# A change to a kernel

A Trainium2 kernel in Tile. Each change is traced through the code before it is run; then its result is given, and at the end why.

## The inputs

From the reference program:

~~~python
D_MODEL = 1024
BATCH = 1
SEQ = 256
DEPTH = 2
HEAD_DIM = 64
A_HEADS = 8
B_HEADS = 8
M_HEADS = 4
M_HEAD_DIM = 128
BRANCH_WIDTH = 512
N_BRANCH = 3
MOBA_BLOCK = 256
MOBA_TOPK = 3
IDX_HEADS = 8
IDX_DIM = 64
IDX_TOPK_MAX = 256
N_MEM = 256
ROPE_THETA = 500000.0
ROT_FRACTION = 4
Q_BLOCK = 128
RMS_EPS = 1e-6
IN_WIDTHS = (
    BRANCH_WIDTH, BRANCH_WIDTH, BRANCH_WIDTH, BRANCH_WIDTH,
    BRANCH_WIDTH, BRANCH_WIDTH, BRANCH_WIDTH, BRANCH_WIDTH,
    IDX_HEADS * IDX_DIM, IDX_DIM, IDX_HEADS,
    BRANCH_WIDTH, BRANCH_WIDTH,
    N_BRANCH * D_MODEL,
)
IN_COLS = sum(IN_WIDTHS)
GLA_HEADS = 4
GLA_WIDTH = GLA_HEADS * HEAD_DIM
GLA_GATE_RANK = 16
GLA_TAU = 16.0
GLA_CHUNK = 64
RWKV_HEADS = 4
RWKV_WIDTH = RWKV_HEADS * HEAD_DIM
RWKV_DECAY_RANK = 64
RWKV_ICLR_RANK = 64
RWKV_VRES_RANK = 32
RWKV_GATE_RANK = 160
RWKV_GN_EPS = 64e-5
NSA_HEADS = 8
NSA_KV_HEADS = 2
NSA_WIDTH = NSA_HEADS * HEAD_DIM
NSA_KV_WIDTH = NSA_KV_HEADS * HEAD_DIM
NSA_CMP_BLOCK = 32
def setup_inputs(seed=0):
    out = dict(first_inputs(seed))
    for name, value in second_inputs(seed + 1).items():
        if name != "x":
            out[name + "_2"] = value
    return out
def setup_inputs(seed=0):
    import zlib
    import numpy as np
    out = dict(_drawn_inputs(seed))
    spreads = {}
    factors = {'norm_g': 3.803,
     'mem_norm_g': 8.0,
     'final_g': 2.699,
     'gla_w_a2_2': 3.524,
     'gla_b_a_2': 8.0,
     'gla_ln_w_2': 7.358,
     'gla_ln_b_2': 8.0,
     'rwkv_mu_vres_2': 3.957,
     'rwkv_w2_2': 8.0,
     'rwkv_a0_2': 8.0,
     'rwkv_v0_2': 8.0,
     'rwkv_k_k_2': 40.163,
     'rwkv_k_a_2': 6.683,
     'rwkv_ln_w_2': 8.0,
     'rwkv_ln_b_2': 33.752,
     'nsa_pos_k_2': 64.0,
     'nsa_pos_v_2': 47.053}
    for name, (base, spread) in spreads.items():
        noise = np.random.default_rng([zlib.crc32(name.encode()), seed]).standard_normal(out[name].shape)
        drawn = base * np.exp(spread * noise) if base else spread * noise
        out[name] = jnp.asarray(drawn.astype(out[name].dtype))
    for name, factor in factors.items():
        out[name] = (out[name] * factor).astype(out[name].dtype)
    return out
~~~

## The kernel

This version passes the check below. Parts that the changes do not touch are left out, as marked.

~~~python
from contextlib import ExitStack, contextmanager
import numpy as np
import concourse.bass as bass
import concourse.tile as tile
from concourse import mybir
F32 = mybir.dt.float32
F32R = mybir.dt.float32r
BF16 = mybir.dt.bfloat16
AF = mybir.ActivationFunctionType
ALU = mybir.AluOpType
AX = mybir.AxisListType
PSUM = bass.MemoryType.PSUM
NEG = -1e30
S = 256
D = 1024
DEPTH = 2
FFN = 2816
W1 = [512] * 8 + [512, 64, 8, 512, 512, 3072]
O1 = np.concatenate([[0], np.cumsum(W1)]).tolist()
(A_Q, A_K, A_V, A_G, B_Q, B_K, B_V, B_G, I_Q, I_K, I_W, M_Q, M_G, MIX) = range(14)
def _lay(w):
    k, c = w.shape
    return w.reshape(k // 128, 128, c).transpose(1, 0, 2).reshape(128, -1)
def stream_plan():
    plan = []
    def proj(tag, get, k, cols):
        for u in range(0, k, 512):
            n = min(512, k - u)
            plan.append((f"{tag}.{u // 512}", n // 128 * cols,
                         lambda i, get=get, u=u, n=n: _lay(get(i)[u:u + n])))
    for l in range(DEPTH):
        def win(a, b, l=l):
            return lambda i: i["w_in"][l][:, a:b]
        for h, (a, b) in enumerate(((O1[I_W], O1[I_W + 1]), (O1[I_K], O1[I_K + 1]))):
            proj(f"iq{l}.{h}", lambda i, l=l, h=h, a=a, b=b: np.concatenate(
                [i["w_in"][l][:, O1[I_Q] + 256 * h:O1[I_Q] + 256 * h + 256], i["w_in"][l][:, a:b]], 1), D, 256 + b - a)
        for nm, s in (("bq", B_Q), ("bk", B_K), ("bv", B_V), ("bg", B_G), ("aq", A_Q), ("ak", A_K), ("av", A_V),
                      ("ag", A_G), ("mq", M_Q), ("mg", M_G)):
            proj(f"{nm}{l}", win(O1[s], O1[s] + 512), D, 512)
        proj(f"mk{l}", lambda i, l=l: i["w_mem_kv"][l][:, :512], D, 512)
        proj(f"mv{l}", lambda i, l=l: i["w_mem_kv"][l][:, 512:], D, 512)
        for g in range(2):
            for b in range(3):
                o = O1[MIX] + 1024 * b + 512 * g
                proj(f"mix{l}.{b}.{g}", win(o, o + 512), D, 512)
            for b in range(3):
                proj(f"br{l}.{b}.{g}", lambda i, l=l, b=b, g=g: i["w_branch"][l][b][:, 512 * g:512 * g + 512],
                     512, 512)
        for u in range(4):
            plan.append((f"wo{l}.{u}", 2048, lambda i, l=l, u=u: _lay(i["w_out"][l][256 * u:256 * u + 256])))
    gla, rw, nsa = 0, 1040, 2096
    for l in range(DEPTH):
        def cols(*rs, l=l):
            return lambda i: np.concatenate([i["w_in_2"][l][:, a:b] for a, b in rs], 1)
        def tail(i, l=l):
            w = i["w_in_2"][l]
            vres = i["w_in_vres_2"][l - 1] if l else np.zeros((D, 32), np.float32)
            return np.concatenate([w[:, rw + 1024:rw + 1056], vres, w[:, 1024:1040]], 1)
        proj(f"r1{l}", cols((rw, rw + 512)), D, 512)
        proj(f"r2{l}", cols((rw + 512, rw + 1024)), D, 512)
        proj(f"r3{l}", tail, D, 80)
        proj(f"g1{l}", cols((0, 512)), D, 512)
        proj(f"g2{l}", cols((512, 1024)), D, 512)
        qcols = [(nsa + 64 * h, nsa + 64 * h + 64) for h in HEADS]
        proj(f"n1{l}", cols(*qcols), D, 512)
        kv = lambda k: (nsa + 512 + 128 * k, nsa + 640 + 128 * k)
        proj(f"n2{l}", cols(kv(0), kv(2), kv(4), kv(1)), D, 512)
        def n3(i, l=l, kv=kv):
            w = i["w_in_2"][l]
            g = w[:, nsa + 1280:nsa + 1304].reshape(D, 8, 3)[:, HEADS].transpose(0, 2, 1).reshape(D, 24)
            return np.concatenate([w[:, slice(*kv(3))], w[:, slice(*kv(5))], g], 1)
        proj(f"n3{l}", n3, D, 280)
        for nm in ("k", "v"):
            for u in range(4):
                plan.append((f"c{nm}{l}.{u}", 1024,
                             lambda i, l=l, nm=nm, u=u: _lay(i[f"nsa_w{nm}1_2"][l][512 * u:512 * u + 512])))
        def wo(i, l=l):
            w = i["w_out_2"][l]
            return np.concatenate([w[:512]] + [w[512 + 64 * h:576 + 64 * h] for h in HEADS], 0)
        for u in range(4):
            plan.append((f"wo2{l}.{u}", 2048, lambda i, u=u, wo=wo: _lay(wo(i)[256 * u:256 * u + 256])))
        for j in range(11):
            proj(f"gu{l}.{j}", lambda i, l=l, j=j: np.concatenate(
                [i[n][l][:, 256 * j:256 * j + 256] for n in ("ffn_w_gate_2", "ffn_w_up_2")], 1), D, 512)
            plan.append((f"dn{l}.{j}", 2048, lambda i, l=l, j=j: _lay(i["ffn_w_down_2"][l][256 * j:256 * j + 256])))
    return plan
HEADS = [0, 4, 1, 5, 2, 6, 3, 7]
PLAN = stream_plan()
OFF = {}
_o = 0
for _n, _c, _f in PLAN:
    OFF[_n] = (_o, _c)
    _o += 128 * _c
STREAM = _o
def consts():
    c = {}
    pos = np.arange(S, dtype=np.float32)[:, None]
    inv = (np.float32(500000.0) ** (-np.arange(8, dtype=np.float32) / np.float32(8))).astype(np.float32)
    ang = pos * inv[None]
    cos, sin = np.cos(ang), np.sin(ang)
    r1 = np.concatenate([cos, cos, -sin, sin], 1)
    c["rope1"] = r1.reshape(2, 128, 32).transpose(1, 0, 2).reshape(128, 64)
    c["ident"] = np.eye(128)
    k = np.arange(128)
    half = 32
    inv = (np.float32(10000.0) ** (-np.arange(half, dtype=np.float32) / np.float32(half))).astype(np.float32)
    ang = pos * inv[None]
    cos, sin = np.cos(ang), np.sin(ang)
    r2 = np.concatenate([cos, cos, -sin, sin], 1)
    c["rope2"] = r2.reshape(2, 128, 128).transpose(1, 0, 2).reshape(128, 256)
    i, j = np.arange(128)[:, None], np.arange(128)[None, :]
    c["mstrict"] = np.concatenate([i < j, i <= j], 1)
    def lvl(m):
        return (i // (2 * m) == j // (2 * m)) & (i % (2 * m) >= m) & (j % (2 * m) < m)
    c["minv"] = np.concatenate([lvl(1) | (i == j)] + [lvl(m) for m in (2, 4, 8, 16, 32)], 1)
    c["mgla"] = np.concatenate([lvl(m).T for m in (1, 2, 4, 8, 16, 32, 64)], 1)
    c["ones64"] = i // 64 == j // 64
    cb = 16 * np.arange(15)[None] + 31
    ok = np.concatenate([(cb <= np.arange(128)[:, None] + 128 * t).astype(np.float32) for t in range(2)], 1)
    c["cmpok"] = ok
    c["cmpneg"] = np.where(ok > 0, 0.0, NEG)
    c["causal"] = np.where(k[None, :] <= k[:, None], 0.0, 1.0)
    return {n: np.ascontiguousarray(v.astype(np.float32)) for n, v in c.items()}
CONST = consts()
class Kern:
    def __init__(self, ctx, tc, ap):
        self.tc, self.nc, self.ap = tc, tc.nc, ap
        pool = lambda n, b, **k: ctx.enter_context(tc.tile_pool(name=n, bufs=b, **k))
        self.cp = pool("const", 1)
        self.wh = pool("whi", 4)
        self.wl = pool("wlo", 4)
        self.wr = pool("raw", 2)
        self.sm = pool("small", 4)
        self.pp, self.pr, self.pa, self.pg = (pool(n, b, space=PSUM) for n, b in (("pp", 2), ("pr", 2), ("pa", 3), ("pg", 1)))
        self.turn = 0
        nc = self.nc
        self.x = []
        for tt in range(2):
            t = self.cp.tile([128, D], F32, name=f"x{tt}")
            nc.sync.dma_start(t, ap["x"][0, 128 * tt:128 * tt + 128, :])
            self.x.append(t)
        self.c = {}
        self.load_consts(self.cp, ("ident", "rope1"))
        self.ident = self.c["ident"]
        self.identb = self.cp.tile([128, 128], BF16, name="identb")
        nc.vector.tensor_copy(self.identb, self.ident)
        self.negb = self.cp.tile([128, 128], BF16, name="negb")
        nc.vector.tensor_scalar(self.negb, self.ident, NEG, None, op0=ALU.mult)
        self.causb = self.cp.tile([128, 128], BF16, name="causb")
        self.load_cast("causal", self.causb)
        self.mhalf = self.cp.tile([128, 16], F32, name="mhalf")
        nc.vector.memset(self.mhalf, -0.5)
        self.one = self.cp.tile([128, 1], F32, name="one")
        nc.vector.memset(self.one, 1.0)
        self.ln10 = self.cp.tile([128, 1], F32, name="ln10")
        nc.vector.memset(self.ln10, float(10 * np.log(2.0)))
    def load_consts(self, pool, names):
        for n in names:
            t = pool.tile(list(CONST[n].shape), mybir.dt.from_np(CONST[n].dtype), name="c_" + n)
            self.nc.scalar.dma_start(t, self.ap["c_" + n])
            self.c[n] = t
    def load_cast(self, n, dst):
        w = CONST[n].shape[1]
        t = self.wr.tile([128, 1024], F32, name="raw")[:, :w]
        self.nc.scalar.dma_start(t, self.ap["c_" + n])
        self.nc.vector.tensor_copy(dst, t)
    @contextmanager
    def block(self, bufs):
        self.bufs = bufs
        with ExitStack() as ctx:
            pool = lambda n, b, **k: ctx.enter_context(self.tc.tile_pool(name=n, bufs=b, **k))
            self.act = pool("act", 1)
            yield
    def u(self, name, *shape, dt=F32):
        tag = TAGS.get(name, name)
        if tag in BUFS0:
            return self.cp.tile([128] + list(shape or (512,)), dt, name=name, tag=tag, bufs=BUFS0[tag])
        return self.act.tile([128] + list(shape or (512,)), dt, name=name, tag=tag, bufs=self.bufs.get(tag, 1))
    def c3(self, name):
        return self.u(name, 2, 256)
    def bank(self, pool, *shape):
        return pool.tile([128] + list(shape or (512,)), F32, name="ps", tag="ps")
    def ps(self, *shape):
        return self.bank(self.pa, *shape)
    def psg(self, *shape):
        return self.bank(self.pg, *shape)
    def psr(self, *shape):
        return self.bank(self.pr, *shape)
    def accs(self):
        return [[self.bank(p) for p in (self.pp, self.pr)] for tt in range(2)]
    def tt_(self, out, a, b, op):
        self.nc.vector.tensor_tensor(out=out, in0=a, in1=b, op=op)
    def stt(self, out, a, s, b, op0, op1, **k):
        self.nc.vector.scalar_tensor_tensor(out, a, s, b, op0=op0, op1=op1, **k)
    def unit(self, name, piece=1024, tag=None):
        nc = self.nc
        off, n = OFF[name]
        src = self.ap["stream"][off:off + 128 * n].rearrange("(p n) -> p n", p=128)
        parts = []
        piece = 512 if tag else piece
        for a in range(0, n, piece):
            b = min(n, a + piece)
            if tag:
                hi, lo = (self.act.tile([128, 512], F32R, name=w, tag=tag, bufs=self.bufs[tag]) for w in ("xhi", "xlo"))
            else:
                hi, lo = self.wh.tile([128, 1024], F32R, name="whi"), self.wl.tile([128, 1024], F32R, name="wlo")
            raw = self.wr.tile([128, 1024], F32, name="raw")[:, :b - a]
            nc.sync.dma_start(raw, src[:, a:b])
            nc.scalar.copy(hi[:, :b - a], raw)
            self.tt_(lo[:, :b - a], raw, hi[:, :b - a].bitcast(F32), ALU.subtract)
            parts.append((hi, lo))
        def cols(a, n):
            h, l = parts[a // piece]
            a %= piece
            return h[:, a:a + n], l[:, a:a + n]
        return cols
    def mm3(self, out, a, b, start, stop):
        mm = self.nc.tensor.matmul
        mm(out, a[0], b[0], start=start, stop=False)
        mm(out, a[0], b[1], start=False, stop=False)
        mm(out, a[1], b[0], start=False, stop=stop)
    def next_pool(self):
        self.turn ^= 1
        return (self.pr, self.pp)[self.turn]
    def proj_tok(self, xT, tag, cols, done, pool, skew=False, then=None, hold=()):
        args = [(tag, cols, done, pool)] + ([then] if then else [])
        ps, ws = [], []
        for i, (tag, cols, _, pool) in enumerate(args):
            ps.append([self.bank(p) for p in (pool if isinstance(pool, tuple) else (pool, pool))])
            ws.append([self.unit(f"{tag}.{u}", 1024 // cols * cols, hold[u] if i and u < len(hold) else None) for u in range(2)])
        order = [(0, kc, tt) for kc in range(8) for tt in range(2)]
        m = 4 * len(hold)
        if skew:
            order = [(i, kc, tt) for tt in range(2) for i in range(len(args)) for kc in range(m if i else 8)]
        order += [(1, kc, tt) for kc in range(m, 8) for tt in range(2) if then]
        for i, kc, tt in order:
            _, cols, done, _ = args[i]
            self.mm3(ps[i][tt][:, :cols], xT.tok(kc, tt), ws[i][kc // 4](kc % 4 * cols, cols), kc == 0, kc == 7)
            if kc == 7:
                done(tt, ps[i][tt])
    def proj_feat(self, tag, xT, done, pool, kch=8):
        ps = [self.bank(p, 2, 256) for p in (pool if isinstance(pool, tuple) else (pool, pool))]
        ws = [self.unit(f"{tag}.{u}") for u in range(kch // 4)]
        for kc in range(kch):
            for c in range(4):
                self.mm3(ps[c // 2][:, c % 2, :], ws[kc // 4](kc % 4 * 512 + 128 * c, 128), xT.both(kc),
                         kc == 0 and c % 2 == 0, kc == kch - 1 and c % 2 == 1)
        for p in range(2):
            done(p, ps[p])
    def out_proj(self, tags, parts, ps, ws, first=0, n=None, skew=0):
        n = n or len(tags)
        def go(i, w, tt):
            h, lo = parts[i]
            sl = slice(128 * tt, 128 * tt + 128)
            for kk in range(2):
                for cg in range(2):
                    self.mm3(ps[tt][cg], (h[:, kk, sl], lo[:, kk, sl]), w(1024 * kk + 512 * cg, 512),
                             first + i + kk == 0, first + i == n - 1 and kk == 1)
        w = [ws[i] if i in ws else self.unit(t) for i, t in enumerate(tags)]
        m = len(tags) - skew
        order = [(i, tt) for i in range(m) for tt in range(2)] + [(i, tt) for tt in range(2) for i in range(m, len(tags))]
        for i, tt in order:
            go(i, w[i], tt)
    def split(self, src, h, l, scale=1.0):
        nc = self.nc
        if scale == 1.0:
            nc.scalar.copy(h, src)
            self.tt_(l, src, h.bitcast(F32), ALU.subtract)
        else:
            nc.scalar.activation(h, src, AF.Copy, scale=scale)
            self.stt(l, src, scale, h.bitcast(F32), ALU.mult, ALU.subtract)
    def transposed(self, ps, srcs):
        pt = ps(4, 128)
        for j, s in enumerate(srcs):
            self.nc.tensor.transpose(pt[:, j], s, self.ident)
        return pt[:, :len(srcs)]
    def transp(self, src, dst, tt):
        pt = self.transposed(self.psg, [src[:, 128 * j:128 * j + 128] for j in range(4)])
        self.nc.scalar.copy(dst[:, :, 128 * tt:128 * tt + 128], pt)
    def bcast(self, ap_row):
        t = [self.u("row") for cg in range(2)]
        for cg in range(2):
            self.nc.scalar.dma_start(t[cg], ap_row[512 * cg:512 * cg + 512].partition_broadcast(128))
        return t
    def rms(self, xs, g, xT, ps=None, out=None):
        nc = self.nc
        for tt in range(2):
            x = xs[tt]
            ss = self.sm.tile([128, 2], F32, name="ss")
            o = out[tt] if out is not None else self.u("xn", D)
            for cg in range(2):
                cs = slice(512 * cg, 512 * cg + 512)
                if ps is not None:
                    self.tt_(x[:, cs], ps[tt][cg], x[:, cs], ALU.add)
                nc.scalar.activation(xT.h[cg][:, :, 128 * tt:128 * tt + 128], x[:, cs].rearrange("p (c s) -> p c s", c=4), AF.Square,
                                     accum_out=ss[:, cg:cg + 1])
            ms = self.sm.tile([128, 2], F32, name="ms")
            self.tt_(ms[:, 0:1], ss[:, 0:1], ss[:, 1:2], ALU.add)
            nc.vector.tensor_scalar(ms[:, 1:2], ms[:, 0:1], 1.0 / D, 1e-6, op0=ALU.mult, op1=ALU.add)
            rs = self.sm.tile([128, 1], F32, name="rs")
            nc.gpsimd.tensor_tensor(out=rs, in0=ms[:, 1:2], in1=self.mhalf[:, 0:1], op=ALU.pow)
            for cg in range(2):
                cs = slice(512 * cg, 512 * cg + 512)
                self.stt(o[:, cs], x[:, cs], rs, g[cg], ALU.mult, ALU.mult)
                if xT is not None:
                    xT.put(o[:, cs], cg, tt)
    def deep_norm(self, x, ps, w, b, xT=None, out=None):
        nc = self.nc
        for tt in range(2):
            t = [self.u("dn") for cg in range(2)]
            st = self.sm.tile([128, 2, 6], F32, name="dn_s")
            for cg in range(2):
                cs = slice(512 * cg, 512 * cg + 512)
                self.stt(t[cg], x[tt][:, cs], ALPHA, ps[tt][cg], ALU.mult, ALU.add)
                nc.vector.bn_stats(out=st[:, cg], in_=t[cg])
            mv = self.sm.tile([128, 4], F32, name="dn_m")
            nc.vector.bn_aggr(out=mv[:, 0:2], in_=st.rearrange("p a b -> p (a b)"))
            nc.vector.tensor_scalar(mv[:, 2:3], mv[:, 1:2], 1e-5, None, op0=ALU.add)
            nc.gpsimd.tensor_tensor(out=mv[:, 3:4], in0=mv[:, 2:3], in1=self.mhalf[:, 0:1], op=ALU.pow)
            for cg in range(2):
                self.stt(t[cg], t[cg], mv[:, 0:1], w[cg], ALU.subtract, ALU.mult)
            for cg in range(2):
                cs = slice(512 * cg, 512 * cg + 512)
                self.stt(x[tt][:, cs], t[cg], mv[:, 3:4], b[cg], ALU.mult, ALU.add)
                if xT is not None:
                    xT.put(x[tt][:, cs], cg, tt)
                if out is not None:
                    nc.sync.dma_start(out[0, 128 * tt:128 * tt + 128, cs], x[tt][:, cs])
    def rope1(self, tt, ps, nh, dst):
        tab = self.c["rope1"][:, 32 * tt:32 * tt + 32]
        p3 = ps[:, :64 * nh].rearrange("p (h d) -> p h d", d=64)
        d3 = dst.rearrange("p (h d) -> p h d", d=64)
        self.nc.scalar.copy(d3[:, :, 16:], p3[:, :, 16:])
        t1 = self.u("ro1", 8, 16)[:, :nh]
        t2 = self.u("ro2", 8, 16)[:, :nh]
        bc = lambda a, n: tab[:, None, a:a + n].to_broadcast([128, nh, n])
        self.tt_(t1, p3[:, :, :16], bc(0, 16), ALU.mult)
        self.tt_(t2[:, :, 0:8], p3[:, :, 8:16], bc(16, 8), ALU.mult)
        self.tt_(t2[:, :, 8:16], p3[:, :, 0:8], bc(24, 8), ALU.mult)
        self.tt_(d3[:, :, :16], t1, t2, ALU.add)
    def rope_proj(self, tag, hT, name, skew=False):
        dst = self.u(name, 4, 256)
        def done(tt, ps):
            q = self.u("rq")
            self.rope1(tt, ps, 8, q)
            self.transp(q, dst, tt)
        self.proj_tok(hT, tag, 512, done, self.next_pool(), skew)
        return dst
    def tok_proj(self, wtag, xT, name, done=None):
        dst = [self.u(name) for tt in range(2)]
        def d(tt, ps):
            if done is None:
                self.nc.scalar.copy(dst[tt], ps)
            else:
                done(dst[tt], ps)
        self.proj_tok(xT, wtag, 512, d, self.next_pool())
        return dst
    def silu2(self, dst, ps):
        t = self.u("tg")
        self.nc.scalar.activation(t, ps, AF.Tanh, scale=0.5)
        self.stt(dst, t, 1.0, ps, ALU.add, ALU.mult)
    def softmax_pv(self, sv, heads, nk, scale, vt, o, ocol, den, first, last):
        nc = self.nc
        nh = len(heads)
        mx = self.sm.tile([128, 4], F32, name="mx")
        nc.vector.tensor_reduce(out=mx[:, :nh], in_=sv, axis=AX.X, op=ALU.max)
        nb = self.sm.tile([128, 4], F32, name="nb")
# ... lines 368 to 401 left out
    def gate_out(self, o, den, g2, nh, ysT, tt):
        rd = self.sm.tile([128, 8], F32, name="rd")
        self.nc.vector.reciprocal(rd[:, :nh], den[:, :nh])
        y = self.u("yb")
        d = 512 // nh
        self.tt_(y.rearrange("p (h d) -> p h d", h=nh), o.rearrange("p (h d) -> p h d", h=nh),
                 rd[:, :nh, None].to_broadcast([128, nh, d]), ALU.mult)
        self.tt_(y, y, g2, ALU.mult)
        ysT.put(y, 0, tt, 0.5)
    def index_mask(self, iqT, ikT, wi, tt):
# ... lines 412 to 439 left out
        m8 = self.sm.tile([128, 8], F32, name="m8")
# ... lines 441 to 457 left out
        def proj():
            mk = self.u("mk", 4, 256)
            self.proj_feat(f"mk{l}", mT, lambda p, ps: nc.scalar.copy(mk[:, 2 * p:2 * p + 2, :], ps), self.next_pool())
            return mk, self.tok_proj(f"mv{l}", mT, "mv")
        return proj
    def attend(self, qT, kT, v, g2, ysT, masks):
        for tt in range(2):
            o = self.ps()
            den = self.sm.tile([128, 8], F32, name="den")
            self.causal_attn(qT[:, :, 128 * tt:128 * tt + 128], lambda pr, h, n: kT[pr, h // 2, :n], lambda k, h: v[k][:, 64 * h:64 * h + 64],
                             tt, o, den, masks and masks[tt])
            self.gate_out(o, den, g2[tt], 8, ysT, tt)
    def attend_mem(self, mq, mk, mv, g2, ysT):
        for tt in range(2):
            o = self.ps()
            den = self.sm.tile([128, 8], F32, name="den")
            for hp in range(2):
                s3 = self.ps(2, 256)
                for i in range(2):
                    h = 2 * hp + i
                    self.nc.tensor.matmul(s3[:, i], mq[:, h, 128 * tt:128 * tt + 128], mk[:, h, :], start=i == 0, stop=i == 1)
                self.softmax_pv(s3, [2 * hp, 2 * hp + 1], 2, 128 ** -0.5, lambda k, h: mv[k][:, 128 * h:128 * h + 128],
                                o, lambda h: slice(128 * h, 128 * h + 128), den, hp == 0, hp == 1)
            self.gate_out(o, den, g2[tt], 4, ysT, tt)
    def block1_layer(self, l, hT, mem):
# ... lines 483 to 485 left out
        ikT = self.act.tile([128, 256], F32, name="ikT")
        wi = [self.sm.tile([128, 8], F32, name="wi") for tt in range(2)]
# ... lines 488 to 506 left out
        def branch(n, masks):
            qT = self.rope_proj(f"{n}q{l}", hT, "qT")
            kT = self.rope_proj(f"{n}k{l}", hT, "kT")
            v = self.tok_proj(f"{n}v{l}", hT, "v")
            g2 = self.tok_proj(f"{n}g{l}", hT, "g", self.silu2)
            y = Feat(self, 4, "ys")
            self.attend(qT, kT, v, g2, y, masks)
            return y
# ... lines 515 to 530 left out
                def up(p, ps, gi=gi, b=b):
                    t = gts[gi][p]
                    self.stt(t, t, 1.0, ps, ALU.add, ALU.mult)
                    i = 2 * gi + p
                    if b:
                        self.tt_(acc[i], acc[i], t, ALU.add)
                    else:
                        acc[i] = t
# ... lines 539 to 547 left out
    def shifted(self, ps, mu, nu, out, np_=128):
        for c, o in enumerate(out):
            p = ps[:np_, c]
            self.nc.scalar.activation(o, p, AF.Copy, scale=nu[:, c:c + 1])
            self.stt(o[:, 1:256], p[:, 0:255], mu[:, c:c + 1], o[:, 1:256], ALU.mult, ALU.add)
    def rwkv_inputs(self, l, xT, P, hp):
        R = {n: self.c3("r_" + n) for n in "rkv"}
        wg = self.c3("r_wg")
        wa, g0 = wg[:, 0], wg[:, 1]
        tl = self.act.tile([128, 256], F32, name="r_tail")
        outs = {(1, 0): R["r"], (1, 1): R["k"], (2, 0): R["v"], (2, 1): wg}
        def done(g):
            def f(p, ps):
                m = 4 * (g - 1) + 2 * p
                self.shifted(ps, P[:, P_MU + m:P_MU + m + 2], hp[:, 10 + m:12 + m], [outs[g, p][:, 0], outs[g, p][:, 1]])
            return f
# ... lines 564 to 571 left out
    def low_rank(self, psum, P, off, r0, r1, rhs):
        ps = psum(2, 256)
        for c in range(2):
            self.nc.tensor.matmul(ps[:, c], P[r0:r1, off + 128 * c:off + 128 * c + 128], rhs[r0:r1], start=c == 0, stop=c == 1)
        return ps
    def tanh_half(self, ps, hb):
        t = self.c3("th")
        for c in range(2):
            self.nc.scalar.activation(t[:, c], ps[:, c], AF.Tanh, bias=hb[:, c:c + 1], scale=0.5)
        return t
    def head_norm(self, o, eps, wb, name):
        nc = self.nc
        h8 = lambda a: a.rearrange("p t (h d) -> p (t h) d", d=64)
        sm = self.sm.tile([128, 4, 8], F32, name="hn")
# ... lines 586 to 599 left out
    def rwkv(self, l, R, wa, g0, tl, P, hp, rows, out):
# ... lines 601 to 613 left out
        ref = self.sm.tile([128, 2, 2], F32, name="r_ref")
# ... lines 615 to 624 left out
        G = self.sm.tile([128, 2], F32, name="r_G")
# ... lines 626 to 650 left out
        AR = [self.c3("r_AR") for _ in range(2)]
# ... lines 652 to 673 left out
        bs = self.sm.tile([128, 8], F32, name="r_bs")
# ... lines 675 to 681 left out
        def products(tt, nm, st):
            for j in range(2):
                pr = slice(64 * j, 64 * j + 64)
                ps = self.psr(2, 2, 128)
                for c in range(2):
                    mm(ps[:, c], st[pr, c, 128 * tt:128 * tt + 128], ar4[tt][pr, :, c, :], start=c == 0, stop=c == 1)
                m = self.u("r_M", 2, 2, 128)
                self.tt_(m, ps, mst, ALU.mult)
                M[tt][nm, j] = m
# ... lines 691 to 713 left out
        for q in range(1, 6):
            X = []
# ... lines 716 to 751 left out
        for tt in both:
            n = 64 * (tt + 1)
            WU = self.u("r_WU", 4, 128)
# ... lines 755 to 767 left out
        tiles = [(TM[tt], M[tt], WUs[tt], V[tt]) for tt in both]
# ... lines 769 to 779 left out
        Z = self.act.tile([128, 2, 2, 64], F32, name="r_Z")
# ... lines 781 to 796 left out
        for tt in range(2):
            tm, M, WU, V = tiles[tt]
            if tt:
# ... lines 800 to 803 left out
                RW = self.u("r_RW", 2, 128)
# ... lines 805 to 812 left out
            self.tt_(y[:, tt], yp.rearrange("p h d -> p (h d)"), yv[:, tt], ALU.add)
        yn = self.head_norm(y, 64e-5, rows[1], "r_yn")
        self.tt_(yn, yn, out, ALU.add)
        self.tt_(out, yn, g2, ALU.mult)
    def out_feat(self, ys, scale):
        h, lo = self.u("oh", 2, 256, dt=F32R), self.u("ol", 2, 256, dt=F32R)
        for tt in range(2):
            pt = self.transposed(self.ps, [ys[tt][:, 128 * c:128 * c + 128] for c in range(2)])
            sl = slice(128 * tt, 128 * tt + 128)
            self.split(pt, h[:, :, sl], lo[:, :, sl], scale)
        return h, lo
# ... lines 824 to 826 left out
        def done(p, ps):
            if p == 0:
                nc.scalar.mul(q, ps, 0.125)
            else:
                nc.scalar.copy(k, ps)
        self.proj_feat(f"g1{l}", xT, done, self.pp)
        v, g2 = self.c3("g_v"), self.c3("g_g")
        def done2(tt, ps):
            nc.scalar.copy(v[:, tt], ps[:, 0:256])
            nc.scalar.activation(g2[:, tt], ps[:, 256:512], AF.Tanh, scale=0.5)
            self.stt(g2[:, tt], g2[:, tt], 1.0, ps[:, 256:512], ALU.add, ALU.mult)
# ... lines 838 to 854 left out
    def gla(self, ins, b, rows, out):
# ... lines 856 to 859 left out
        ST = [self.u("g_S", 2, 2, 128) for j in range(2)]
# ... lines 861 to 870 left out
        for lv in range(8):
# ... lines 872 to 875 left out
            E = self.c3("g_E")
# ... lines 877 to 898 left out
        for h in range(4):
# ... lines 900 to 903 left out
            mm(o[:, 1, hs], off[:, j, c], v[:, 0, hs], start=False, stop=h == 3)
        yn = self.head_norm(o, 1e-5, rows[0], "g_yn")
        self.tt_(out, yn, g2, ALU.mult)
    def rope2(self, tt, ps, nh, dst):
        tab = self.c["rope2"][:, 128 * tt:128 * tt + 128]
        p3 = ps[:, :64 * nh].rearrange("p (h d) -> p h d", d=64)
        d3 = dst[:, :64 * nh].rearrange("p (h d) -> p h d", d=64)
        t = self.u("ro")
        t3 = t[:, :64 * nh].rearrange("p (h d) -> p h d", d=64)
        bc = lambda a, n: tab[:, None, a:a + n].to_broadcast([128, nh, n])
        self.tt_(d3, p3, bc(0, 64), ALU.mult)
        self.tt_(t3[:, :, 0:32], p3[:, :, 32:64], bc(64, 32), ALU.mult)
        self.tt_(t3[:, :, 32:64], p3[:, :, 0:32], bc(96, 32), ALU.mult)
        self.tt_(d3, d3, t3, ALU.add)
    def nsa_inputs(self, l, xT):
        nc = self.nc
        kT = {n: self.act.tile([128, 256], F32, name=f"n_k{n}") for n in "sw"}
        KX = {n: self.act.tile([128, 2, 128], F32, name=f"n_x{n}") for n in "kv"}
        vt = {n: [self.act.tile([128, 128], F32, name=f"n_v{n}{tt}") for tt in range(2)] for n in "sw"}
        gc = [self.sm.tile([128, 24], F32, name="n_gc") for tt in range(2)]
# ... lines 924 to 940 left out
        def vdone(tt, ps):
            for i, n in enumerate("sw"):
                nc.scalar.copy(vt[n][tt], ps[:, 128 * i:128 * i + 128])
            nc.scalar.activation(gc[tt], ps[:, 256:280], AF.Tanh, scale=0.5)
            nc.vector.tensor_scalar(gc[tt], gc[tt], 1.0, 0.5, op0=ALU.add, op1=ALU.mult)
        qT = [self.u("n_qT", 4, 128) for tt in range(2)]
        def qdone(tt, ps):
            t = self.u("n_q")
            self.rope2(tt, ps, 8, t)
            nc.scalar.copy(qT[tt], self.transposed(self.ps, [t[:, 128 * j:128 * j + 128] for j in range(4)]))
# ... lines 951 to 953 left out
    def nsa_compress(self, l, KX, P):
# ... lines 955 to 957 left out
        for n, po in (("k", P_POSK), ("v", P_POSV)):
            X = self.u("n_X", 16, 2, 15)
# ... lines 960 to 962 left out
            X = X.rearrange("p c g b -> p c (g b)")
# ... lines 964 to 979 left out
            hd = self.act.tile([128, 2, 2, 16], F32, name=f"n_hid{n}")
# ... lines 981 to 984 left out
        kc = self.act.tile([128, 2, 15], F32, name="n_kc")
# ... lines 986 to 993 left out
        nc.gpsimd.memset(hv, 0.0)
        for j in range(4):
            nc.gpsimd.tensor_copy(hv[:, :, :, j, 0:16], hid["v"])
        ps = self.ps(2, 64)
        for g in range(2):
            for hc in range(2):
                mm(ps[:, g], hv[:, hc, g], P[:, P_W2V + 128 * hc:P_W2V + 128 * hc + 64], start=g + hc == 0, stop=g + hc == 2)
        vc = []
        for g in range(2):
            bd = self.act.tile([128, 4, 64], F32, name=f"n_vc{g}")
            nc.gpsimd.memset(bd, 0.0)
            for j in range(4):
                pr = slice(32 * j, 32 * j + 32)
                nc.scalar.mul(bd[pr, j], ps[pr, g], 0.5)
            vc.append(bd)
        return kc, vc
    def nsa_direct(self, qT, kT, vt, gc, out):
        nc = self.nc
        h3 = lambda a: a.rearrange("p (h d) -> p h d", d=64)
        for tt in range(2):
            acc = out[tt]
            den = self.sm.tile([128, 2, 8], F32, name="n_den")
            cf = self.sm.tile([128, 2, 8], F32, name="n_cf")
            gate = gc[tt].rearrange("p (b h) -> p b h", b=3)
            for i, n in enumerate("sw"):
                o = self.ps()
                self.causal_attn(qT[tt], lambda pr, h, m: kT[n][pr, :m], lambda k, h: vt[n][k][:, 64 * (h % 2):64 * (h % 2) + 64],
                                 tt, o, den[:, i])
                nc.vector.reciprocal(cf[:, i], den[:, i])
                self.tt_(cf[:, i], cf[:, i], gate[:, 1 + i], ALU.mult)
                t = acc if i == 0 else self.u("n_t")
                self.tt_(h3(t), h3(o), cf[:, i, :, None].to_broadcast([128, 8, 64]), ALU.mult)
                if i:
                    self.tt_(acc, acc, t, ALU.add)
    def nsa_compressed(self, qT, gc, kc, vc, out):
        nc = self.nc
        mm = nc.tensor.matmul
        cst = self.c
        for tt in range(2):
            acc = out[tt]
            den = self.sm.tile([128, 8], F32, name="n_cden")
            cf = self.sm.tile([128, 8], F32, name="n_ccf")
            gate = gc[tt].rearrange("p (b h) -> p b h", b=3)
            ps = self.ps(4, 2, 15)
            for j in range(4):
                mm(ps[:, j], qT[tt][:, j], kc, start=j == 0, stop=j == 3)
            s = self.u("n_s", 8, 15)
            ok = lambda nm: cst[nm][:, None, 15 * tt:15 * tt + 15]
            self.tt_(s, ps.rearrange("p j g b -> p (j g) b"), ok("cmpneg").to_broadcast([128, 8, 15]), ALU.add)
            mx = self.sm.tile([128, 8], F32, name="n_mx")
            nc.vector.tensor_reduce(out=mx, in_=s, axis=AX.X, op=ALU.max)
            self.tt_(s, s, mx[:, :, None].to_broadcast([128, 8, 15]), ALU.subtract)
            nc.scalar.activation(s, s, AF.Exp, scale=0.125)
            nc.vector.tensor_reduce(out=den, in_=s, axis=AX.X, op=ALU.add)
            nc.vector.reciprocal(cf, den)
            self.tt_(cf, cf, gate[:, 0], ALU.mult)
            pc = self.u("n_pc", 2, 4, 32)
            nc.gpsimd.memset(pc, 0.0)
            for g in range(2):
                self.tt_(pc[:, g, :, 0:15], s.rearrange("p (j g) b -> p g j b", g=2)[:, g], ok("cmpok").to_broadcast([128, 4, 15]), ALU.mult)
            pt = self.transposed(self.ps, [pc[:, g].rearrange("p j b -> p (j b)") for g in range(2)])
            pT = self.u("n_pT", 2, 128)
            nc.scalar.copy(pT, pt)
            oc = self.ps(2, 4, 64)
            for g in range(2):
                mm(oc[:, g], pT[:, g], vc[g], start=g == 0, stop=g == 1)
            t = self.u("n_t", 4, 2, 64)
            c3 = cf.rearrange("p (j g) -> p g j", g=2)
            for g in range(2):
                self.tt_(t[:, :, g], oc[:, g], c3[:, g, :, None].to_broadcast([128, 4, 64]), ALU.mult)
            self.tt_(acc, acc, t.rearrange("p j g d -> p (j g d)"), ALU.add)
    def block2_layer(self, l, xT):
        nc = self.nc
        P = self.act.tile([128, P_N], F32, name="P2")
        nc.scalar.dma_start(P, self.ap["p2"][l])
        rows = []
        for n in range(2):
            rows.append(self.c3("rows2"))
            nc.scalar.dma_start(rows[n], self.ap["rows2"][l, 512 * n:512 * n + 512].partition_broadcast(128))
        hp = self.sm.tile([128, 19], F32, name="hp2")
        nc.gpsimd.tensor_scalar(hp[:, 10:19], P[:, P_MU:P_MU + 9], -1.0, 1.0, op0=ALU.mult, op1=ALU.add)
        nc.gpsimd.tensor_scalar(hp[:, 0:6], P[:, P_W0:P_W0 + 6], 0.5, None, op0=ALU.mult)
        nc.gpsimd.tensor_scalar(hp[:, 6:8], P[:, P_KA:P_KA + 2], 0.5, None, op0=ALU.mult)
        nc.gpsimd.tensor_scalar(hp[:, 8:10], hp[:, 6:8], -1.0, 1.0, op0=ALU.mult, op1=ALU.add)
        yr, yg = self.c3("yr"), self.c3("yg")
        yn = [self.u("yn") for tt in range(2)]
        qT, kT, KX, vt, gc = self.nsa_inputs(l, xT)
        R, wa, g0, tl = self.rwkv_inputs(l, xT, P, hp)
        rwkv = self.rwkv(l, R, wa, g0, tl, P, hp, rows, yr)
        next(rwkv)
        self.nsa_direct(qT, kT, vt, gc, yn)
        gi = self.gla_inputs(l, xT)
        kc, vc = self.nsa_compress(l, KX, P)
        self.nsa_compressed(qT, gc, kc, vc, yn)
        held = {1: self.unit(f"wo2{l}.2", tag="A")}
        next(rwkv, None)
        held[0] = self.unit(f"wo2{l}.1")
        held[2] = self.unit(f"wo2{l}.3", tag="R")
        b = self.gla_decay(tl, P)
        self.gla(gi, b, rows, yg)
        ps = self.accs()
        parts = [self.out_feat([yr[:, 0], yr[:, 1]], 0.5), self.out_feat([yn[0][:, 0:256], yn[1][:, 0:256]], 1.0),
                 self.out_feat([yn[0][:, 256:512], yn[1][:, 256:512]], 1.0), self.out_feat([yg[:, 0], yg[:, 1]], 0.5)]
        self.out_proj([f"wo2{l}.{u}" for u in (1, 2, 3, 0)], parts, ps, held, skew=3)
        return ps
    def ffn(self, l, xT):
        nc = self.nc
        ps = self.accs()
        pools = ((self.pa, self.pa), (self.pa, self.pg))
        def act(gate, up):
            t = self.c3("f_t")
            nc.scalar.activation(t, gate, AF.Tanh, scale=0.5)
            self.stt(t, t, 1.0, gate, ALU.add, ALU.mult)
            self.tt_(t, t, up, ALU.mult)
            return t
        def feat(j):
            h, lo = self.u("f_h", 2, 256, dt=F32R), self.u("f_l", 2, 256, dt=F32R)
            pts = []
            def done(p, pt):
                pts.append(pt)
                if p:
                    self.split(act(*pts), h, lo, 0.5)
            self.proj_feat(f"gu{l}.{j}", xT, done, pools[j % 2])
            return h, lo
        def tok(*js):
            outs = [(self.u("f_h", 2, 256, dt=F32R), self.u("f_l", 2, 256, dt=F32R)) for j in js]
            def done(o):
                def f(tt, pt):
                    t = self.u("f_t")[:, :256]
                    nc.scalar.activation(t, pt[:, :256], AF.Tanh, scale=0.5)
                    self.stt(t, t, 1.0, pt[:, :256], ALU.add, ALU.mult)
                    self.tt_(t, t, pt[:, 256:], ALU.mult)
                    pt = self.transposed(self.ps, [t[:, 128 * c:128 * c + 128] for c in range(2)])
                    sl = slice(128 * tt, 128 * tt + 128)
                    self.split(pt, o[0][:, :, sl], o[1][:, :, sl], 0.5)
                return f
            a, b = [(f"gu{l}.{j}", 512, done(o), pool) for j, o, pool in zip(js, outs, pools)]
            self.proj_tok(xT, *a, True, b, ("R",))
            return outs
        parts = dict(enumerate(tok(0, 1)))
        for j in range(2, 11):
            if j == 9:
                held = [self.unit(f"dn{l}.{k}", tag="R") for k in (8, 9)]
            parts[j] = feat(j)
            if j < 9:
                self.out_proj([f"dn{l}.{j - 2}"], [parts.pop(j - 2)], ps, {}, j - 2, 11)
        js = sorted(parts)
        self.out_proj([f"dn{l}.{j}" for j in js], [parts[j] for j in js], ps, dict(enumerate(held, 1)), js[0], 11, 3)
        return ps
    def run(self, out, stop=None):
        nc = self.nc
        x = self.x
        with self.block(BUFS1):
            mem = self.mem_kv(0)
            ps = None
            for l in range(DEPTH):
                hT = Feat(self, 8, "hT")
                self.rms(x, self.bcast(self.ap["norm_g"][l]), hT, ps)
                ps = self.block1_layer(l, hT, mem)
                if l + 1 < DEPTH:
                    mem = self.mem_kv(l + 1)
        with self.block(BUFS2):
            self.load_consts(self.act, [n for n in CONST if n not in self.c and n not in ("minv", "mgla", "causal")])
            for n, dt in (("minv", BF16), ("mgla", mybir.dt.uint8)):
                self.c[n] = self.act.tile(list(CONST[n].shape), dt, name="c_" + n)
                self.load_cast(n, self.c[n])
            self.minv = self.c["minv"]
            self.vfirst = self.act.tile([128, 2, 256], F32, name="vfirst")
            xT = Feat(self, 8, "xT")
            self.rms(x, self.bcast(self.ap["final_g"]), xT, ps, x)
            if stop == "b1":
                for tt in range(2):
                    nc.sync.dma_start(out[0, 128 * tt:128 * tt + 128, :], x[tt])
                return
            for l in range(DEPTH):
                ln = [self.bcast(self.ap[n + "_2"][l]) for n in ("ln1_w", "ln1_b")]
                ps = self.block2_layer(l, xT)
                xT = Feat(self, 8, "xT")
                self.deep_norm(x, ps, *ln, xT)
                ln = [self.bcast(self.ap[n + "_2"][l]) for n in ("ln2_w", "ln2_b")]
                ps = self.ffn(l, xT)
                last = l == DEPTH - 1
                xT = None if last else Feat(self, 8, "xT")
                self.deep_norm(x, ps, *ln, xT, out if last else None)
class Feat:
    def __init__(self, kern, n, name):
        self.k = kern
        self.h = [kern.u(name + "h", 4, 256, dt=F32R) for _ in range(n // 4)]
        self.l = [kern.u(name + "l", 4, 256, dt=F32R) for _ in range(n // 4)]
    def put(self, src, g, tt, scale=1.0):
        pt = self.k.transposed(self.k.ps, [src[:, 128 * j:128 * j + 128] for j in range(4)])
        sl = slice(128 * tt, 128 * tt + 128)
        self.k.split(pt, self.h[g][:, :, sl], self.l[g][:, :, sl], scale)
    def tok(self, kc, tt):
        sl = slice(128 * tt, 128 * tt + 128)
        return self.h[kc // 4][:, kc % 4, sl], self.l[kc // 4][:, kc % 4, sl]
    def both(self, kc):
        return self.h[kc // 4][:, kc % 4], self.l[kc // 4][:, kc % 4]
BUFS0 = dict(xT=4, row=4)
BUFS1 = dict(ys=6, xn=3, qk=5, mv=2, vg=10, rq=3, tg=2, A=9, ro1=4, ro2=4, iacc=2, iwork=2, imask=2, ik2=2)
BUFS2 = dict(R=23, A=10, L=7, G=6, yn=2, rows2=2, n_pc=2, n_s=2)
TAGS = {n: t for t, names in {
    "ys": "ysh ysl mTh mTl", "xn": "mem xn", "qk": "iqT qT kT mqT", "vg": "v g gt",
    "A": "pexp ptsb yb irel mh ml n_X n_Xh n_Xl n_x2 n_hv n_t n_pT ro n_k n_dup n_q",
    "L": "g_z g_az g_b g_S g_off g_E g_yn g_ynx g_ynq dn",
    "xT": "xTh xTl hTh hTl", "G": "g_q g_k g_v g_g n_qT",
    "R": "r_r r_k r_v r_wg th ld cs ep en vd kk2 ssg kn r_AR r_B ke r_K r_tm r_M r_P r_Q r_X r_rhs r_yv r_WU r_co r_kt "
         "r_g2 r_y r_RW r_yn r_ynx r_ynq dsh f_h f_l f_t oh ol",
}.items() for n in names.split()}
ALPHA = float((2 * DEPTH) ** 0.25)
SMALL = ["x", "mem", "norm_g", "mem_norm_g", "final_g", "ln1_w_2", "ln1_b_2", "ln2_w_2", "ln2_b_2"]
P_MU, P_W0, P_A0, P_V0, P_KK, P_KA, P_BA, P_RK, P_POSK, P_POSV, P_W2K, P_W2V, P_WA, P_G2, P_TAIL = (
    0, 9, 11, 13, 15, 17, 19, 21, 25, 41, 57, 313, 569, 825, 1081)
P_N = 1337
def params2(i, l):
    p = np.zeros((128, P_N), np.float32)
    def put(o, v):
        p[:, o:o + v.size // 128] = v.reshape(-1, 128).T
    mu = i["rwkv_mu_2"][l]
    put(P_MU, mu[:1024])
    p[0:32, P_MU + 8] = mu[1024:1056]
    if l:
        p[32:64, P_MU + 8] = i["rwkv_mu_vres_2"][l - 1]
        put(P_V0, i["rwkv_v0_2"][l - 1])
        p[32:64, P_TAIL:P_TAIL + 256] = i["rwkv_v2_2"][l - 1]
    put(P_W0, i["rwkv_w0_2"][l])
    put(P_A0, i["rwkv_a0_2"][l])
    put(P_KK, i["rwkv_k_k_2"][l])
    put(P_KA, i["rwkv_k_a_2"][l])
    put(P_BA, i["gla_b_a_2"][l])
    rk = i["rwkv_r_k_2"][l]
    for c in range(2):
        for j in range(2):
            p[64 * j:64 * j + 64, P_RK + 2 * c + j] = rk[2 * c + j]
    for o, n in ((P_POSK, "k"), (P_POSV, "v")):
        put(o, i[f"nsa_pos_{n}_2"][l])
    for o, n in ((P_W2K, "k"), (P_W2V, "v")):
        w = i[f"nsa_w{n}2_2"][l]
        p[:, o:o + 256] = _lay(np.concatenate([w, w], 1))
    p[0:64, P_WA:P_WA + 256] = i["rwkv_w2_2"][l]
    p[64:128, P_WA:P_WA + 256] = i["rwkv_a2_2"][l]
    p[:, P_G2:P_G2 + 256] = i["rwkv_g2_2"][l][:128]
    p[0:32, P_TAIL:P_TAIL + 256] = i["rwkv_g2_2"][l][128:]
    p[64:80, P_TAIL:P_TAIL + 256] = i["gla_w_a2_2"][l]
    return p
def host_arrays(inputs):
    i = {k: np.asarray(v) for k, v in inputs.items()}
    arrays = {"stream": np.concatenate([np.ascontiguousarray(f(i)).reshape(-1) for _, _, f in PLAN])}
    arrays["p2"] = np.stack([params2(i, l) for l in range(DEPTH)])
    arrays["rows2"] = np.stack([np.concatenate([i[n][l] for n in ("gla_ln_w_2", "gla_ln_b_2", "rwkv_ln_w_2",
                                                                  "rwkv_ln_b_2")]) for l in range(DEPTH)])
    for n in SMALL:
        arrays[n] = np.ascontiguousarray(i[n])
    for n, v in CONST.items():
        arrays["c_" + n] = v
    return arrays
def build(nc, arrays, stop=None):
    ap = {n: nc.dram_tensor(f"in_{n}_dram", a.shape, mybir.dt.from_np(a.dtype), kind="ExternalInput").ap()
          for n, a in arrays.items()}
    out = nc.dram_tensor("out_0_dram", (1, S, D), F32, kind="ExternalOutput").ap()
    with tile.TileContext(nc) as tc:
        with ExitStack() as ctx:
            Kern(ctx, tc, ap).run(out, stop)
def kernel(**inputs):
    import concourse.bacc as _bacc
    from concourse.bass_utils import run_bass_kernel_spmd as _run
    nc = _bacc.Bacc("TRN2", target_bir_lowering=False, num_devices=1)
    arrays = host_arrays(inputs)
    build(nc, arrays)
    r = _run(nc, [{f"in_{n}_dram": a for n, a in arrays.items()}], core_ids=[0])
    return r.results[0]["out_0_dram"]
~~~

## The check

Each version is built for the chip and then run in the instruction-level simulator with its race detector on. The run must end, and the outputs must be finite and agree with the reference within bounds. A version can fail by a data race, a semaphore race, a deadlock, NaN or inf, wrong values, a read of memory that it has not written, or a refusal by the build. The simulator fills memory that was never written with NaN and refuses most reads of bytes that still belong to an earlier tile. Tile gives a tile its slot at its first write; tiles of one tag take their slots in the order in which the code first writes them, while other ready work may be reordered; a deadlock over slots is found when the kernel is built.

## Change 1, to the kernel above

~~~diff
--- before.py
+++ after.py
@@ -128,7 +128,7 @@
         pool = lambda n, b, **k: ctx.enter_context(tc.tile_pool(name=n, bufs=b, **k))
         self.cp = pool("const", 1)
         self.wh = pool("whi", 4)
-        self.wl = pool("wlo", 4)
+        self.wl = pool("wlo", 3)
         self.wr = pool("raw", 2)
         self.sm = pool("small", 4)
         self.pp, self.pr, self.pa, self.pg = (pool(n, b, space=PSUM) for n, b in (("pp", 2), ("pr", 2), ("pa", 3), ("pg", 1)))
@@ -1191,7 +1191,7 @@
         return self.h[kc // 4][:, kc % 4], self.l[kc // 4][:, kc % 4]
 BUFS0 = dict(xT=4, row=4)
 BUFS1 = dict(ys=6, xn=3, qk=5, mv=2, vg=10, rq=3, tg=2, A=9, ro1=4, ro2=4, iacc=2, iwork=2, imask=2, ik2=2)
-BUFS2 = dict(R=23, A=10, L=7, G=6, yn=2, rows2=2, n_pc=2, n_s=2)
+BUFS2 = dict(R=24, A=11, L=7, G=6, yn=2, rows2=2, n_pc=2, n_s=2)
 TAGS = {n: t for t, names in {
     "ys": "ysh ysl mTh mTl", "xn": "mem xn", "qk": "iqT qT kT mqT", "vg": "v g gt",
     "A": "pexp ptsb yb irel mh ml n_X n_Xh n_Xl n_x2 n_hv n_t n_pT ro n_k n_dup n_q",
~~~

### Trace

1. The hunks.
   - `self.wl = pool("wlo", 3)`: the `wlo` pool (tag `wlo`, [128,1024] F32R, 4096 B per partition a slot) goes from 4 slots to 3. `whi` stays at 4 and `raw` at 2.
   - `BUFS2`: tag `R` goes from 23 to 24 and tag `A` from 10 to 11, in the second block's `act` pool. No shape, index, PSUM bank or hand-written semaphore changes.

2. Space. The printed `R` and `A` tiles are at most 512 fp32, which is 2048 B each (`f_h` 2×256, `r_M` 2×2×128, `n_X` 480 words). The second block gains 2 × 2048 = 4096 B and `wlo` returns 4096 B, so the net is zero there; the first block only shrinks. Some `A` tiles (`n_hv`) are made in left-out lines, but growth is small. Space gives no refusal.

3. Extra `R` and `A` slots only let a first write happen sooner, and readers still hold their own tiles. This hunk adds no wait.

4. `wlo` in a plain `proj_tok`. `unit` makes one lo tile per 1024 columns; with `cols=512` a unit has 4×512 = 2048 columns, so 2 lo tiles, and two units give lo0 to lo3. lo0 serves kc 0,1; lo1 kc 2,3; lo2 kc 4,5; lo3 kc 6,7. Does lo3, written before any matmul in the code, block for ever? Without skew the order is kc outer, tt inner, so lo0's last reader is kc=1, tt=1, which needs nothing from lo3. lo0 then frees and lo3 is written. This closes, at a cost in overlap. `proj_feat` is likewise kc-outer and closes the same way.

5. `out_proj` with `skew=3`. In `block2_layer`, `held[0]` holds two lo tiles and `wo2.0` takes two more; the others sit in tags `A` and `R`. Here m = 1, so part 0 runs for both tt first and releases its lo tiles before part 3 is needed. The end of `ffn` has the same form: `dn7` is part 0, `dn8` and `dn9` are in `R`, and `dn10` is last. Both close.

6. `ffn.tok` calls `self.proj_tok(xT, *a, True, b, ("R",))`. Here `ws[0]` takes lo0 to lo3; `ws[1]` unit 0 goes to `R` (4 pieces, 8 tiles); `ws[1]` unit 1 takes lo4, lo5. m = 4. The order is tt0: i0 kc 0..7, i1 kc 0..3; then tt1: i0 kc 0..7, i1 kc 0..3; then i1 kc 4..7.
   With 4 slots lo0 to lo3 all fit, and lo4 comes in once tt1 has passed kc 1.
   With 3 slots, lo3 needs lo0, lo1 or lo2 freed. Each is read again by tt1, i0: lo0 at kc 0,1, lo1 at kc 2,3, lo2 at kc 4,5. So lo3's write waits for a tt1 matmul.

7. Can the tt1 matmuls be moved ahead of tt0 kc 6? They write another PSUM tile, `ps[0][1]`, and have no data dependence on tt0 kc 6, so reordering ready work could rescue this. The question is whether `ps[0][1]` can get its slot. `outs` uses `pools = ((self.pa, self.pa), (self.pa, self.pg))`, so `ps[0][0]`, `ps[0][1]` and `ps[1][0]` all carry tag `ps` of `pa`. At tt0 kc 7 `done(0, ...)` runs `self.transposed(self.ps, ...)`, whose `pt` is also a `pa` tile.
   First-write order in `pa`, by the code: `ps[0][0]` (tt0 i0 kc 0), `pt` (after tt0 i0 kc 7), `ps[1][0]` (tt0 i1 kc 0), `ps[0][1]` (tt1 i0 kc 0).
   Tiles of one tag are first written in that order, so `ps[0][1]` cannot be started before `pt`.

8. The circle: `pt` transposes `t`, which comes from `ps[0][0]` after tt0 kc 7; kc 6 and 7 read lo3; lo3 waits for lo0, lo1 or lo2; each is released only by tt1 i0 matmuls; the first of these writes `ps[0][1]`, which follows `pt`. Every edge is a printed line or the tag order. The three `pa` slots do not help, since the order rather than the count binds. If the PE simply kept code order, tt1 would stand behind tt0 kc 6 as well.

9. Other places. `rope_proj` has a `skew` argument whose True calls, if any, lie in left-out lines of `block1_layer`; they are not needed for the finding. With `skew` in one projection and `done` going through `psg`, the verdict would depend on unseen pools.

10. Weighing. Space, `R`, `A`, plain projections and `out_proj` close. The first `tok(0, 1)` in `ffn` closes a cycle over slots on every schedule that respects tag order, and such a cycle is found when the kernel is built, before any value or race is examined. The forecast is a deadlock.

Verdict before the run: it deadlocks (chance of passing: 4 in 100).

### Result

The version deadlocked.

~~~text
DeadlockException: Deadlock detected!
Tile wlo_9333 (needed by I-9337, InstTensorTensor from kernel.py::192) is waiting for a slot of tag 'wlo' (without tag= or offset=, a tile's tag is its name) of pool 'wlo' (bufs=3); all of that tag's slots are held by wlo_9315, wlo_9321, wlo_9327.
Tile row_11160 (needed by I-11162, InstDMACopy from kernel.py::283) is waiting for a slot of tag 'row' (without tag= or offset=, a tile's tag is its name) of pool 'const' (bufs=4); all of that tag's slots are held by row_9296, row_9297, row_9300, row_9301.
Tile raw_9372 (needed by I-9373, InstDMACopy from kernel.py::208) is waiting for a slot of tag 'raw' (without tag= or offset=, a tile's tag is its name) of pool 'raw' (bufs=2); all of that tag's slots are held by raw_9334, raw_9366.
Tile whi_9364 (needed by I-9368, InstTensorCopy from kernel.py::209) is waiting for a slot of tag 'whi' (without tag= or offset=, a tile's tag is its name) of pool 'whi' (bufs=4); all of that tag's slots are held by whi_9314, whi_9320, whi_9326, whi_9332.
If the tiles on a line above must be live at the same time, raise bufs= for their tag or give some of them another tag.
  line 1262, in kernel: build(nc, arrays)
  line 1254, in build: with tile.TileContext(nc) as tc:
~~~

## Trying a fix

Steps 6 to 8 found it: `wlo_9333` is lo3, and `wlo_9315`, `wlo_9321`, `wlo_9327` are lo0 to lo2, filling `bufs=3`. The first projection can hold fewer `wlo` tiles: its second unit can use `R`, keeping the skew and every new count.

~~~diff
--- before.py
+++ after.py
@@ -228,5 +228,5 @@
         for i, (tag, cols, _, pool) in enumerate(args):
             ps.append([self.bank(p) for p in (pool if isinstance(pool, tuple) else (pool, pool))])
-            ws.append([self.unit(f"{tag}.{u}", 1024 // cols * cols, hold[u] if i and u < len(hold) else None) for u in range(2)])
+            ws.append([self.unit(f"{tag}.{u}", 1024 // cols * cols, hold[0] if hold and u != i else None) for u in range(2)])
         order = [(0, kc, tt) for kc in range(8) for tt in range(2)]
         m = 4 * len(hold)
~~~

The tt0 matmuls of the first projection then need only two `wlo` tiles; the second projection brings two more, the last of which waits for tt1 kc 1, free by then. `R` carries 16 weight tiles, four `f_h`/`f_l` and four `f_t`, 24 in all even without release. No pool grows. The risk is a later wait over `R` or `wlo` in the second layer, which the first deadlock could have hidden; the printed orders close there. Chance of passing: 88 in 100.

The patched version passed the check.

The patch cures the fault for the check, and the passing build bears out the count behind it; the patched version was not run on a chip. The whole change and the skew stay. What it gives up is room in `R`: the first product's second unit now takes eight slots. `hold[0]` drops any later entry of `hold`; the one printed call passes a single entry. A call in left-out lines that passes `hold`, if there is one, is not seen here.

## Why change 1 failed

The rule that decides the case is the stated one that tiles of one tag are first written in code order: the tt 1 accumulator follows the `pt` of `done` in `pa`, so a free PSUM slot cannot bring tt 1 forward. Before the change, the fourth `wlo` slot protected this loop, since all the lo tiles of the first product fitted; the fifth tile is first read only after the first product's tt 1 matmuls.

On a chip. The build stops while the instructions are being ordered, so no program exists and nothing reaches a chip.

The trace in hindsight. The forecast was right. Steps 6 to 8 decided it, and they hold: the message names the wait over `wlo` that they describe, the edge through `pa` rests on the printed code and the stated order, and the patched version, which in `ffn` only moves one unit of the first product out of `whi` and `wlo`, passes with three `wlo` slots.

Step 2's balance, 2 × 2048 B against 4096 B, holds for the printed tiles, and it named `n_hv` as unseen; the patched version keeps those counts and was not refused for space. Step 9 left open a skewed `rope_proj`. It is wrong to call the pools unseen there: `rope_proj` passes `self.next_pool()`, so both accumulators lie in `pr` or `pp`, and its `transp` takes `pt` from `pg`. The tt 1 accumulator is therefore not ordered behind `pt`, and its matmuls can come forward to free a `wlo` slot. Steps 4 and 5 judged places that partly come after the stall; the pass shows that they close with three slots, the `out_proj` at the end of `ffn` included. No second fault showed.

To carry over. When a weight pool loses a slot, count the tiles that a skewed loop reads in its first token pass and again in its second; if they exceed the slots, check whether the second pass's accumulator is ordered behind a tile that needs the first pass finished.
